# A change to a kernel

A Trainium2 kernel in raw Bass. Each change is traced through the code before it is run; then its result is given, and at the end why.

## The inputs

From the reference program:

~~~python
D_MODEL = 1024
BATCH = 1
SEQ = 256
DEPTH = 1
GRID_W = 64
NA_HEADS = 8
NA_HEAD_DIM = 64
NA_ROWS = 8
NA_COLS = 16
SWA_Q_HEADS = 8
SWA_KV_HEADS = 2
SWA_HEAD_DIM = 64
SWA_WINDOW = 128
SWA_BLOCK = 128
ROPE_THETA = 10000.0
N_EXPERTS = 32
TOP_K = 4
D_FF_EXPERT = 1024
SWIGLU_LIMIT = 7.0
SWIGLU_ALPHA = 1.702
EXPERT_BLOCK = 256
RMS_EPS = 1e-5
NA_WIDTH = NA_HEADS * NA_HEAD_DIM
SWA_Q_WIDTH = SWA_Q_HEADS * SWA_HEAD_DIM
SWA_KV_WIDTH = SWA_KV_HEADS * SWA_HEAD_DIM
IN_SIZES = (NA_WIDTH, NA_WIDTH, NA_WIDTH, SWA_Q_WIDTH, SWA_KV_WIDTH, SWA_KV_WIDTH, D_MODEL, D_MODEL)
D_IN = sum(IN_SIZES)
IN_SPLITS = tuple(int(v) for v in np.cumsum(IN_SIZES)[:-1])
kernel_name = 'hybrid_natten_swa_moe_encoder'
_drawn_inputs = setup_inputs
def setup_inputs(seed: int = 0) -> dict:
    key = jax.random.key(seed)
    ks = jax.random.split(key, 18)
    f32 = jnp.float32
    def nrm(k, shape, scale):
        return jax.random.normal(k, shape, f32) * scale
    return {
        'x': nrm(ks[0], (BATCH, SEQ, D_MODEL), 1.0),
        'norm1_g': 1.0 + nrm(ks[1], (DEPTH, D_MODEL), 0.02),
        'w_in': nrm(ks[2], (DEPTH, D_MODEL, D_IN), D_MODEL ** -0.5),
        'b_in': nrm(ks[3], (DEPTH, D_IN), 0.02),
        'na_rpb': nrm(ks[4], (DEPTH, NA_HEADS, 2 * NA_ROWS - 1, 2 * NA_COLS - 1), 0.5),
        'swa_sinks': nrm(ks[5], (DEPTH, SWA_Q_HEADS), 1.0),
        'w_up_a': nrm(ks[6], (DEPTH, NA_WIDTH, D_MODEL), NA_WIDTH ** -0.5),
        'w_up_b': nrm(ks[7], (DEPTH, SWA_Q_WIDTH, D_MODEL), SWA_Q_WIDTH ** -0.5),
        'w_out': nrm(ks[8], (DEPTH, D_MODEL, D_MODEL), D_MODEL ** -0.5),
        'norm2_g': 1.0 + nrm(ks[9], (DEPTH, D_MODEL), 0.02),
        'w_router': nrm(ks[10], (DEPTH, D_MODEL, N_EXPERTS), D_MODEL ** -0.5),
        'b_router': nrm(ks[11], (DEPTH, N_EXPERTS), 0.01),
        'w1': nrm(ks[12], (DEPTH, N_EXPERTS, D_MODEL, 2 * D_FF_EXPERT), D_MODEL ** -0.5),
        'b1': nrm(ks[13], (DEPTH, N_EXPERTS, 2 * D_FF_EXPERT), 0.02),
        'w2': nrm(ks[14], (DEPTH, N_EXPERTS, D_FF_EXPERT, D_MODEL), D_FF_EXPERT ** -0.5),
        'b2': nrm(ks[15], (DEPTH, N_EXPERTS, D_MODEL), 0.02),
        'final_g': 1.0 + nrm(ks[16], (D_MODEL,), 0.02),
    }
def setup_inputs(seed=0):
    import zlib
    import numpy as np
    out = dict(_drawn_inputs(seed))
    spreads = {}
    factors = {'swa_sinks': 64.0,
     'b1': 14.988,
     'b2': 17.365,
     'final_g': 23.39,
     'norm1_g': 3.84,
     'norm2_g': 4.646,
     'b_router': 5.13}
    for name, (base, spread) in spreads.items():
        noise = np.random.default_rng([zlib.crc32(name.encode()), seed]).standard_normal(out[name].shape)
        drawn = base * np.exp(spread * noise) if base else spread * noise
        out[name] = __import__('jax').numpy.asarray(drawn.astype(out[name].dtype))
    for name, factor in factors.items():
        out[name] = (out[name] * factor).astype(out[name].dtype)
    return out
~~~

## The kernel

This version passes the check below. Parts that the changes do not touch are left out, as marked.

~~~python
from contextlib import ExitStack
import numpy as np
import concourse.bass as bass
from concourse import mybir
F32 = mybir.dt.float32
BF16 = mybir.dt.bfloat16
I32 = mybir.dt.int32
ALU = mybir.AluOpType
ACT = mybir.ActivationFunctionType
AX = mybir.AxisListType
P = 128
D = 1024
T = 256
MT = T // P
KD = D // P
GRID_W, ROWS, NA_ROWS, NA_COLS = 64, 4, 8, 16
HEADS, DH = 8, 64
NA_W = HEADS * DH
KV_HEADS = 2
WINDOW = 128
THETA = 10000.0
E, TOPK, FF = 32, 4, 1024
LIMIT, ALPHA, EPS = 7.0, 1.702, 1e-5
D_IN = 3 * NA_W + NA_W + 2 * KV_HEADS * DH + 2 * D
SCALE = DH ** -0.5
CW = 256
SLOT_F = 2048
SLOTS = 12
N_IN = D_IN // CW
N_UP = 4
N_OUT = D // CW
PRE = N_IN + N_UP + N_OUT
PAIR_F = 2 * SLOT_F
PAIRS = SLOTS // 2
W1_CH, W2_CH = D // (2 * P), FF // (4 * P)
HELD = 10
HELD_EARLY = 6
CAP = 64
PARTS = 3
OVER = 16
OVER_MAX = T * TOPK // (CAP + 1)
NBC = E + OVER
DR = 6
RPB_W = 2 * NA_COLS - 1
# ... lines 45 to 51 stand in the diff
CONST = {}
_at = 0
for _n, _w in _W_KEPT + _W_ATTN:
    CONST[_n] = slice(_at, _at + _w)
    _at += _w
CONST_W = _at
def shape_constants():
    c = np.zeros((P, CONST_W), np.float32)
    half = DH // 2
# ... lines 61 to 78 left out
    col = i % GRID_W
    first = np.clip(col - NA_COLS // 2, 0, GRID_W - NA_COLS)[:, None]
# ... lines 81 to 85 left out
    c[:, CONST["swa_mask"]] = np.where(np.abs(k - q) <= WINDOW, 0.0, NEG).reshape(P, MT * T)
    c[:, CONST["before"]] = i[:, None] < i[None, :]
    c[:, CONST["slot"]] = i[None, :] % CAP
# ... lines 89 to 94 stand in the diff
        self.eng, self.sem, self.base, self.n = eng, sem, 0, 0
    def link(self, ins):
# ... lines 97 to 103 stand in the diff
            return ctx.enter_context(nc.sbuf_tensor(name, shape, dt))
        def sem(name):
            return ctx.enter_context(nc.semaphore(name))
        ring = sb("ring", [P, SLOTS, SLOT_F])
        cst = sb("cst", [P, KEPT_W])
        hT = sb("hT", [P, KD, T])
        h2 = hT[:].rearrange("p k t -> p (k t)").rearrange("p (m d) -> p m d", m=MT)
# ... lines 111 to 116 left out
            return arena[:, left[0] - n:left[0]]
# ... lines 118 to 133 stand in the diff
        kaT = cut(1024, 1024).rearrange("p (b t) -> p b t", t=T)
        oT = cut(2048, 2048).rearrange("p (b t) -> p b t", t=T)
        xg = cut(0, 512)
        xgT = cut(512, 512)
# ... lines 138 to 140 left out
        down_s = cut(3072, 512)
        scatT = cut(3584, 256)
        pick = cut(3840, 128).rearrange("p (m s) -> p m s", m=MT)
# ... lines 144 to 147 left out
        kraw = sb("kraw", [P, T])
# ... lines 149 to 156 left out
        b2_sb = tables[0:E, 0:D]
# ... lines 158 to 163 left out
        vec = sb("vec", [P, n_vec])
        gf_b = held[:, 0, 0:D]
        sink_b = sb("sink_b", [P, HEADS])
# ... lines 167 to 173 stand in the diff
        mx = sb("mx", [P, 2, 2])
# ... lines 175 to 181 stand in the diff
        neg_top = sb("neg_top", [P, MT])
        g_sum = sb("g_sum", [P, MT])
        above = sb("above", [P, MT, E])
        equal = sb("equal", [P, MT, E])
        nth = sb("nth", [P, MT, E])
        chosen = sb("chosen", [P, MT, E])
        place = sb("place", [P, MT, NBC])
        share = sb("share", [P, MT, NBC])
        is_exp = sb("is_exp", [PARTS * E, NBC])
        shareT, placeT = rtmp[0:E, 0, :], rtmp[0:E, 1, :]
# ... lines 192 to 194 left out
        over = sb("over", [E, OVER])
        ctrl = sb("ctrl", [1, OVER + 1], I32)
        b1_pick = sb("b1_pick", [PARTS * E, CAP], BF16)
        bank = ctx.enter_context(nc.psum_tensor("bank", [P, 8, 512], F32))
        quarter = lambda b: bank[:, b, :].rearrange("p (a t) -> p a t", t=P)
        half_ = lambda b: bank[:, b, :].rearrange("p (a t) -> p a t", t=T)
# ... lines 201 to 207 stand in the diff
        ident_landed, consts_landed, vec_landed = sem("ident_landed"), sem("consts_landed"), sem("vec_landed")
        kept_consts_landed, held_landed = sem("kept_consts_landed"), sem("held_landed")
# ... lines 210 to 212 left out
        route_landed, b1_landed, b2_landed = sem("route_landed"), sem("b1_landed"), sem("b2_landed")
        b1_split = sem("b1_split")
        landed = [sem(f"chunk_landed{n}") for n in range(SLOTS)]
        pair_landed = [sem(f"pair_landed{n}") for n in range(PAIRS)]
        chunk_used = sem("chunk_used")
        dve_step = sem("dve_step")
        pool_step = sem("pool_step")
        ones_set, ssq_act = sem("ones_set"), sem("ssq_act")
        msq_ready, rstd_ready = sem("msq_ready"), sem("rstd_ready")
        proj_read_dve, proj_read_act = sem("proj_read_dve"), sem("proj_read_act")
        masked_bias, rope_done, rope_ready = sem("masked_bias"), sem("rope_done"), sem("rope_ready")
# ... lines 224 to 231 stand in the diff
        tr_done, tr_ready, list_done, ctrl_ready = sem("tr_done"), sem("tr_ready"), sem("list_done"), sem("ctrl_ready")
        pick_ready, pick_g_ready, b1_pick_ready = sem("pick_ready"), sem("pick_g_ready"), sem("b1_pick_ready")
        xg_done, xg_ready, xgT_done, xgT_ready = sem("xg_done"), sem("xg_ready"), sem("xgT_done"), sem("xgT_ready")
# ... lines 235 to 241 stand in the diff
            if at.start < KEPT_W:
                return cst[:, at]
            return attn_cst[:, at.start - KEPT_W:at.stop - KEPT_W]
        def slot_of(chunk):
            return chunk % SLOTS
        def landings(chunk):
            return 16 * (chunk // SLOTS + 1)
# ... lines 249 to 254 left out
        BLK = W1_CH + W2_CH
# ... lines 256 to 263 left out
        LAST_PLAIN = TURN_C[-1]
# ... lines 265 to 273 stand in the diff
            return half_(BF)[:, 1, :] if (c, a) == (0, 1) else half_(c % 3)[:, a, :]
        block = ctx.enter_context(nc.Block())
        @block.sync
        def _(sp):
            for n, ks in enumerate(FIRST):
                cols = slice(ks.start * CW, ks.stop * CW)
                sp.dma_start(xT[:, ks, :], xT_in[:, ks, :]).then_inc(xT_landed[n], 16)
                sp.dma_start(ring[:, 0, cols], w_in[0][:, cols]).then_inc(first_landed[n] if n < 2 else landed[0], 16)
# ... lines 282 to 289 left out
            for n in range(1, PRE):
                if n >= SLOTS:
                    sp.wait_ge(chunk_used, n - SLOTS + 1)
                sp.dma_start(ring[:, slot_of(n), :], chunk_source(n)).then_inc(landed[slot_of(n)], 16)
                if n == 2:
                    sp.dma_start(attn_cst, consts[:, KEPT_W:]).then_inc(consts_landed, 16)
# ... lines 296 to 306 stand in the diff
                    sp.wait_ge(scores_done, UNITS)
                    for part in range(PARTS):
                        sp.dma_start(b1_raw[part * E:(part + 1) * E, :], b1[0]).then_inc(b1_landed, 16)
# ... lines 310 to 312 left out
            def load_held(first, last):
                for n in range(first, last):
                    sp.dma_start(held[:, n, :], pair_source(E - HELD + n, BLK - 1, slice(SLOT_F, PAIR_F))).then_inc(held_landed, 16)
            def load_expert(e, blk, has_held=False):
                for c in range(BLK):
                    cols = slice(0, SLOT_F if has_held and c == BLK - 1 else PAIR_F)
                    sp.wait_ge(chunk_used, used_before(blk, c))
                    sp.dma_start(pairs[:, pair_of(c), cols], pair_source(e, c, cols)).then_inc(pair_landed[c], 16)
            sp.wait_ge(o_ready, UNITS)
            load_held(0, HELD_EARLY)
# ... lines 323 to 333 stand in the diff
                load_expert(blk, blk, has_held=True)
            sp.wait_ge(chunk_used, PRE + (E - HELD + 1) * BLK)
            sp.dma_start(gf_b, bcast(final_g, 0, D)).then_inc(final_g_landed, 16)
            sp.wait_ge(ctrl_ready, 1)
# ... lines 338 to 350 left out
            sp.wait_ge(out_stored, 2 * 16 * MT)
        @block.gpsimd
        def _(pool):
            pool.memset(ones[:], 1.0).then_inc(ones_set, 1)
            pool.memset(minus_half[:], -0.5).then_inc(pool_step, 1)
            pool.wait_ge(pool_step, 1)
            def power(n, tiles, count):
                pool.wait_ge(msq_ready, count)
                pool.tensor_tensor(rstd[:, n, tiles], msq[:, n, tiles], minus_half[:, tiles], ALU.pow).then_inc(rstd_ready, 1)
# ... lines 360 to 362 left out
            for hd in range(HEADS):
                v = na_bias[:, hd, :].rearrange("p (a c) -> p a c", c=GRID_W)
# ... lines 365 to 375 stand in the diff
        def _(pe):
            def project_first():
                w = ring[:, 0, :].rearrange("p (k n) -> p k n", n=CW)
                for n, ks in enumerate(FIRST):
                    pe.wait_ge(first_landed[n] if n < 2 else landed[0], 16)
# ... lines 381 to 386 left out
                last.then_inc(chunk_used, 1)
            def sum_squares():
                pe.wait_ge(ones_set, 1)
                pe.wait_ge(sq_sum_ready, 1)
                for m in range(MT):
                    last = pe.matmul(bank[:, BQ, m:m + 1], sq_sum[:, m * P:(m + 1) * P], ones[:, 0:1], start=True, stop=True)
                last.then_inc(ssq_done, 1)
# ... lines 394 to 398 left out
            def project(c):
# ... lines 400 to 406 left out
                dst = half_(c % 3)
# ... lines 408 to 429 left out
            def scores(u):
# ... lines 431 to 437 left out
                for qt in range(MT):
                    for i in range(2):
                        rows = slice(DH * i, DH * i + DH)
# ... lines 441 to 458 left out
            def attend(u):
# ... lines 460 to 465 left out
                for kt in range(2):
                    for i in range(2):
                        col = (2 * pair + i) * DH if u < 4 else NA_W + pair // 2 * DH
# ... lines 469 to 496 left out
            for n in range(N_UP):
# ... lines 498 to 501 left out
                if n == 1:
                    pe.wait_ge(o_ready, UNITS)
                    pe.wait_ge(proj_read_act, N_IN - 2 - GATE_C)
                if n == 2:
                    pe.wait_ge(proj_read_act, N_IN - GATE_C)
                w = ring[:, slot_of(c), :].rearrange("p (k n) -> p k n", n=512)
                pe.wait_ge(landed[slot_of(c)], landings(c))
                for j in range(4):
                    for k in range(4):
# ... lines 511 to 574 stand in the diff
                        last = pe.matmul(bank[CAP * a:CAP * (a + 1), BX, :], pick[:, m, :],
                                         h2[:, m, a * 512:(a + 1) * 512], start=m == 0, stop=m == 1)
                last.then_inc(xg_done, 1)
            def turn(dst, src, n, done):
# ... lines 579 to 589 stand in the diff
                    pe.wait_ge(extra_ready, 1)
                    pe.matmul(bank[0:E, BH, 0:1], C("before")[0:E, 0:E], extra[:, 0:1],
# ... lines 592 to 598 left out
                if step == 2:
                    pe.wait_ge(tr_ready, 2)
                    for m in range(MT):
                        tok = slice(m * P, (m + 1) * P)
# ... lines 603 to 607 left out
                    pe.matmul(bank[0:1, BH, 5 * OVER:5 * OVER + 1], extra[:, 0:1], ones[0:E, 0:1],
                              start=True, stop=True).then_inc(list_done, 1)
            def scatter(closes=False):
# ... lines 611 to 617 stand in the diff
                if not closes:
                    last.then_inc(scatter_done, 1)
            parts = [(BG, 0), (BG, 1), (BU, 0), (BU, 1)]
# ... lines 621 to 628 left out
            def expert_block(b, first=False, half=None):
# ... lines 630 to 655 left out
                for f in range(FF // P):
# ... lines 657 to 662 left out
                    if f == TURN_F:
                        pe.wait_ge(xg_ready, b + 2)
# ... lines 665 to 670 left out
                    if f % 4 == 3:
                        last.then_inc(chunk_used, 1)
                if first:
                    pe.wait_ge(b2_landed, 16)
                    add_b2()
# ... lines 676 to 692 stand in the diff
            with pe.Fori(0, HELD) as i:
                expert_block(i + (E - HELD), half=i)
# ... lines 695 to 705 left out
        def _(dve):
            ch = Chain(dve, dve_step)
            def norm1():
# ... lines 709 to 721 left out
                    last = dve.tensor_scalar(diag[:, m, :], C("ident"), rstd[:, 0, m:m + 1], None, ALU.mult)
# ... lines 723 to 726 left out
                scale = kraw[:].rearrange("p (o t) -> p o t", o=1).to_broadcast([P, 2, T])
# ... lines 728 to 730 left out
            def read_projection(c):
                dve.wait_ge(chunk_used, c + 1)
                src = half_(c % 3)
                if c in (4, 5):
                    col = slice((c - 4) * CW, (c - 3) * CW)
# ... lines 736 to 816 left out
            dve.wait_ge(b1_landed, 16 * PARTS)
            mid, low = slice(E, 2 * E), slice(2 * E, 3 * E)
            ch.link(dve.tensor_copy(b1_parts, b1_raw))
            ch.link(dve.tensor_tensor(b1_raw, b1_raw, b1_parts, ALU.subtract))
            dve.tensor_copy(b1_parts[mid, :], b1_raw[mid, :])
# ... lines 822 to 827 stand in the diff
                ga, gb = gates[:, 4 * hf:4 * hf + 4, :], gates[:, KD + 4 * hf:KD + 4 * hf + 4, :]
                lifted = lambda b: bank[:, b:b + 2, :].rearrange("p b (a t) -> p (b a) t", t=T)
                dve.wait_ge(chunk_used, N_IN + 2 * hf + 1)
                dve.tensor_tensor(ga, ga, lifted(UPB[2 * hf]), ALU.mult)
# ... lines 832 to 859 stand in the diff
                last = dve.max(top8[:, m, :], logit[:, m, :])
            ch.link(last)
            dve.tensor_scalar(neg_top[:], top8[:, :, 0], -1.0, None, ALU.mult).then_inc(top_ready, 1)
# ... lines 863 to 866 left out
            for m in range(MT):
                last = dve.tensor_tensor_scan(nth[:, m, :], ones[:, 0:E], equal[:, m, :], n_gt[:, m:m + 1],
                                              ALU.mult, ALU.add)
            ch.link(last)
# ... lines 871 to 890 stand in the diff
            make_pick(bass.ds(0, 1))
            for part in range(PARTS):
                rows = slice(part * E, (part + 1) * E)
# ... lines 894 to 899 stand in the diff
            ch.link(dve.reciprocal(g_sum[:], g_sum[:]))
            inv = g_sum[:].rearrange("p (m o) -> p m o", o=1).to_broadcast([P, MT, E])
            ch.link(dve.tensor_tensor(share[:, :, 0:E], share[:, :, 0:E], inv, ALU.mult))
            def count_blocks():
# ... lines 904 to 909 left out
                dve.tensor_tensor(extra[:, 0:1], extra[:, 1:2], extra[:, 3:4], ALU.add).then_inc(extra_ready, 1)
# ... lines 911 to 913 left out
                ch.link(dve.tensor_scalar(from_j[:], C("over")[0:E, :], extra[:, 1:2], None, ALU.subtract))
# ... lines 915 to 931 left out
            def expert_block(b, first=False):
# ... lines 933 to 935 left out
                    last = dve.tensor_scalar(pick_g[:, m, :], C("slot"), place[:, m, one], share[:, m, one],
                                             ALU.is_equal, ALU.mult)
# ... lines 938 to 945 left out
                dve.wait_ge(chunk_used, b * BLK + PRE + W1_CH)
                dve.tensor_scalar(gate_s, bank[:, BG, :], LIMIT, None, ALU.min).then_inc(gate_ready, 1)
# ... lines 948 to 951 left out
                dve.tensor_tensor(hid, up_s, sig_s, ALU.mult).then_inc(hid_ready, 1)
# ... lines 953 to 958 stand in the diff
                assert ch.n == STEPS
            expert_block(0, first=True)
# ... lines 961 to 963 left out
            with dve.If(n_over > 0):
# ... lines 965 to 967 left out
                    dve.nop()
# ... lines 969 to 981 stand in the diff
            act.dma_start(vec[:], vec_in).then_inc(vec_landed, 16)
            act.dma_start(C("ident"), consts[:, CONST["ident"]]).then_inc(ident_landed, 16)
            act.dma_start(v_bias[:, 0:NA_W], bcast(b_in, 2 * NA_W, NA_W)).then_inc(attn_small_landed, 16)
            act.dma_start(v_bias[:, NA_W:], bcast(b_in, 4 * NA_W + P, P)).then_inc(attn_small_landed, 16)
            act.dma_start(sink_b[:], bcast(swa_sinks, 0, HEADS)).then_inc(attn_small_landed, 16)
            for n, ks in enumerate(FIRST):
                act.wait_ge(xT_landed[n], 16)
                act.activation(square[:, ks, :], xT[:, ks, :], ACT.Square).then_inc(square_done, 1)
# ... lines 990 to 1013 left out
            for c in range(N_IN + 1):
# ... lines 1015 to 1021 left out
                if c == LAST_PLAIN:
# ... lines 1023 to 1043 stand in the diff
            last.then_inc(top_exp, 1)
# ... lines 1045 to 1056 stand in the diff
                               ACT.Identity).then_inc(half_placed, 1)
            def expert_block(b):
                act.wait_ge(gate_ready, b + 1)
                act.activation(sig_s, gate_s, ACT.Sigmoid, scale=ALPHA).then_inc(sigm_ready, 1)
                copy_gathered(b + 1)
# ... lines 1062 to 1068 stand in the diff
            act.wait_ge(held_landed, 16 * HELD)
            with act.Fori(0, HELD) as i:
# ... lines 1071 to 1074 left out
            with act.If(n_over > 0):
                with act.Fori(0, OVER_MAX) as j:
                    with act.If(j < n_over):
                        expert_block(j + E)
                    act.nop()
# ... lines 1080 to 1086 stand in the diff
def tiles_of(inputs):
    def rows_and_columns(w, n, width):
# ... lines 1089 to 1100 left out
    vec = np.concatenate([np.asarray(inputs[n])[0] for n in ("b_in", "norm1_g", "norm2_g")])
# ... lines 1102 to 1108 left out
def kernel(**inputs):
    import concourse.bacc as bacc
    from concourse.bass_utils import run_bass_kernel_spmd
    nc = bacc.Bacc("TRN2", target_bir_lowering=False, num_devices=1, dynamic_dma_scratch_size=1024)
# ... lines 1113 to 1119 stand in the diff
    build_block(nc, *args, out)
    r = run_bass_kernel_spmd(nc, [arrays], core_ids=[0])
    return r.results[0]["out_0"]
~~~

## The check

Each version is built for the chip and then run in the instruction-level simulator with its race detector on. The run must end, and the outputs must be finite and agree with the reference within bounds. A version can fail by a data race, a semaphore race, a deadlock, NaN or inf, wrong values, a read of memory that it has not written, or a refusal by the build. The simulator fills memory that was never written with NaN and refuses most reads of bytes that still belong to an earlier tile.

## Change 1, to the kernel above

~~~diff
--- before.py
+++ after.py
@@ -45,7 +45,7 @@
 RPB = (2 * NA_ROWS - 1) * RPB_W
 NEG = -1.0e30
 FAR = 4096.0
-_W_KEPT = [("ident", P), ("before", P), ("slot", P), ("over", OVER), ("expert", 1), ("groups", PARTS * E)]
+_W_KEPT = [("ident", P), ("before", P), ("slot", P), ("over", OVER), ("expert", 1), ("groups", PARTS * E), ("fold", E)]
 _W_ATTN = [("rot", P), ("dup", 2 * P), ("dup_rot", 2 * P), ("cos", T), ("sin", T), ("na_mask", GRID_W),
            ("swa_mask", MT * T)]
 KEPT_W, ATTN_W = (sum(w for _, w in part) for part in (_W_KEPT, _W_ATTN))
@@ -89,6 +89,7 @@
     c[:, CONST["over"]] = np.arange(OVER)[None, :]
     c[:, CONST["expert"]] = i[:, None]
     c[:, CONST["groups"]] = i[:, None] == np.arange(PARTS * E)[None, :] % E
+    c[:, CONST["fold"]] = i[:, None] % E == np.arange(E)[None, :]
     return c
 class Chain:
     def __init__(self, eng, sem):
@@ -97,7 +98,7 @@
         ins.then_inc(self.sem, 1)
         self.n += 1
         self.eng.wait_ge(self.sem, self.base + self.n)
-def build_block(nc, consts, vec_in, xT_in, x_in, norm1_g, w_in, b_in, na_rpb, swa_sinks, w_up_a, w_up_b, w_out,
+def build_block(nc, consts, vec_in, xT_in, norm1_g, w_in, b_in, na_rpb, swa_sinks, w_up_a, w_up_b, w_out,
                 norm2_g, w_router, b_router, w1, b1, w2, b2, final_g, out):
     with ExitStack() as ctx:
         def sb(name, shape, dt=F32):
@@ -118,16 +119,13 @@
         def late_buf(n):
             right[0] -= n
             return arena[:, right[0]:right[0] + n]
-        x = late_buf(MT * D).rearrange("p (m d) -> p m d", m=MT)
-        g2_b = late_buf(D)
-        UNTIL_NORM2 = 2
+        xT = late_buf(KD * T).rearrange("p (k t) -> p k t", t=T)
         wr = late_buf(KD * E).rearrange("p (k e) -> p k e", e=E)
         gates = late_buf(2 * KD * T).rearrange("p (k t) -> p k t", t=T)
-        xT = x.rearrange("p m d -> p (m d)").rearrange("p (k t) -> p k t", t=T)
         xg1 = gates[:, 0:KD, :]
         square = hT
         merged = gates[:, 0:KD, :]
-        x2T = gates[:, KD:2 * KD, :]
+        x2_sq = gates[:, KD:2 * KD, :]
         work = sb("work", [P, 4224])
         cut = lambda a, n: work[:, a:a + n]
         qaT = cut(0, 1024).rearrange("p (b t) -> p b t", t=T)
@@ -167,7 +165,6 @@
         br_b = sb("br_b", [P, E])
         ones = sb("ones", [P, P])
         minus_half = sb("minus_half", [P, MT])
-        ssq_part = sb("ssq_part", [P, N_OUT, MT])
         ssq = sb("ssq", [P, 3, MT])
         msq = sb("msq", [P, 3, MT])
         rstd = sb("rstd", [P, 3, MT])
@@ -175,7 +172,7 @@
         neg_mx = sb("neg_mx", [P, 2, 2])
         den = sb("den", [P, 2, 2])
         e_sink = sb("e_sink", [P, 2, 2])
-        logT = kraw[0:E, :]
+        logT = kraw
         logit = sb("logit", [P, MT, E])
         top8 = sb("top8", [P, MT, 8])
         n_gt = sb("n_gt", [P, MT])
@@ -201,7 +198,6 @@
         rank_done = sem("rank_done")
         xT_landed = [sem(f"xT_landed{n}") for n in range(3)]
         first_landed = [sem(f"first_chunk_landed{n}") for n in range(2)]
-        x_landed = sem("x_landed")
         xg1_ready, square_done, sq_sum_ready = sem("xg1_ready"), sem("square_done"), sem("sq_sum_ready")
         ssq_done, diag_ready, scale_done = sem("ssq_done"), sem("diag_ready"), sem("scale_done")
         hT_scaled = sem("hT_scaled")
@@ -224,8 +220,9 @@
         scores_done, max_ready, exp_ready = sem("scores_done"), sem("max_ready"), sem("exp_ready")
         prob_ready, probT_done, probT_ready = sem("prob_ready"), sem("probT_done"), sem("probT_ready")
         o_done, o_ready, sig_ready = sem("o_done"), sem("o_ready"), sem("sig_ready")
-        merged_ready, x2_ready = sem("merged_ready"), sem("x2_ready")
-        h2_ready, x2T_done, x2T_ready = sem("h2_ready"), sem("x2T_done"), sem("x2T_ready")
+        merged_ready, out_block_done = sem("merged_ready"), sem("out_block_done")
+        x2T_ready, x2_sq_ready, x2_sum_ready = sem("x2T_ready"), sem("x2_sq_ready"), sem("x2_sum_ready")
+        x2_turned, x2n_ready, wr_ready, x2_ssq_done = sem("x2_turned"), sem("x2n_ready"), sem("wr_ready"), sem("x2_ssq_done")
         logT_done, logT_ready, log_done = sem("logT_done"), sem("logT_ready"), sem("log_done")
         top_ready, top_exp, chosen_ready, count_done = sem("top_ready"), sem("top_exp"), sem("chosen_ready"), sem("count_done")
         place_ready, extra_ready, start_done = sem("place_ready"), sem("extra_ready"), sem("start_done")
@@ -235,7 +232,6 @@
         gate_ready, sigm_ready, hid_ready = sem("gate_ready"), sem("sigm_ready"), sem("hid_ready")
         hidT_done, hidT_ready = sem("hidT_done"), sem("hidT_ready")
         scatT_done, scatT_ready, down_ready, scatter_done = sem("scatT_done"), sem("scatT_ready"), sem("down_ready"), sem("scatter_done")
-        sum_started = sem("sum_started")
         y_done, out_ready, out_stored = sem("y_done"), sem("out_ready"), sem("out_stored")
         def C(name):
             at = CONST[name]
@@ -265,9 +261,10 @@
         BS, BT, BO, BK = 3, 5, 7, 3
         BF, BQ, BR = 4, 6, 7
         UPB = [4, 2, 0, 6]
-        OUTB = [2, 3, 0, 1]
+        OUTB = [2, 3, 0]
         FIRST = [slice(0, 2), slice(2, 4), slice(4, KD)]
-        BG, BU, BX, BH = 4, 5, 6, 7
+        BG, BU, BX, BH = 0, 1, 2, 3
+        BY, LOG, LOGN, SSQ, RANK = 4, 1, 2, 0, 0
         def bcast(v, at, n):
             return bass.AP(v.tensor, at, [[0, P], [1, n]])
         def projected(c, a):
@@ -296,11 +293,7 @@
                     sp.dma_start(cst[:, P:], consts[:, P:KEPT_W]).then_inc(kept_consts_landed, 16)
                 if n == 3:
                     sp.dma_start(tables[:], na_rpb).then_inc(bias_landed, 16)
-                if n == SLOTS:
-                    sp.wait_ge(hT_scaled, KD)
-                    sp.dma_start(x, x_in[0].rearrange("(m p) d -> p m d", p=P)).then_inc(x_landed, 16)
                 if n == 8:
-                    sp.dma_start(g2_b, bcast(norm2_g, 0, D)).then_inc(route_landed, 16)
                     sp.dma_start(wr[:], w_router[0].rearrange("(k p) e -> p k e", p=P)).then_inc(route_landed, 16)
                     sp.dma_start(br_b[:], bcast(b_router, 0, E)).then_inc(route_landed, 16)
                 if n == PRE - 2:
@@ -323,11 +316,8 @@
             load_expert(0, 0)
             sp.wait_ge(b1_split, 1)
             sp.dma_start(b2_sb, b2[0]).then_inc(b2_landed, 16)
-            sp.wait_ge(logT_done, 1)
-            load_held(HELD_EARLY, HELD - UNTIL_NORM2)
-            sp.wait_ge(h2_ready, MT)
-            sp.wait_ge(sum_started, 1)
-            load_held(HELD - UNTIL_NORM2, HELD)
+            sp.wait_ge(x2_ssq_done, 1)
+            load_held(HELD_EARLY, HELD)
             with sp.Fori(1, E - HELD) as blk:
                 load_expert(blk, blk)
             with sp.Fori(E - HELD, E) as blk:
@@ -365,11 +355,6 @@
                 mask = C("na_mask").rearrange("p (o c) -> p o c", o=1).to_broadcast([P, DR, GRID_W])
                 pool.tensor_tensor(v, v, mask, ALU.add).then_inc(masked_bias, 1)
             power(1, slice(0, MT), 2)
-            pool.wait_ge(route_landed, 48)
-            pool.wait_ge(rstd_ready, 2)
-            pool.tensor_tensor(h2[:, 1, :], x[:, 1, :], g2_b, ALU.mult).then_inc(pool_step, 1)
-            pool.wait_ge(pool_step, 2)
-            pool.tensor_scalar(h2[:, 1, :], h2[:, 1, :], rstd[:, 1, 1:2], None, ALU.mult).then_inc(h2_ready, 1)
             power(2, slice(0, 1), 3)
             power(2, slice(1, 2), 4)
         @block.tensor
@@ -511,64 +496,70 @@
                         last = pe.matmul(half_(UPB[n] + j // 2)[:, j % 2, :], w[:, k, j * P:(j + 1) * P],
                                          oT[:, 4 * branch + k, :], start=k == 0, stop=k == 3)
                 last.then_inc(chunk_used, 1)
-            LOG = 7
-            def router(n):
-                pe.wait_ge(x2_ready, n + 1)
-                dst = half_(4 + n % 2)
-                if n >= 2:
-                    pe.wait_ge(x2T_ready, n - 1)
-                for j in range(2):
-                    for m in range(MT):
-                        last = pe.transpose(dst[:, j, m * P:(m + 1) * P], x[:, m, n * CW + j * P:n * CW + (j + 1) * P],
-                                            C("ident"))
-                last.then_inc(x2T_done, 1)
-            def router_product(n):
-                pe.wait_ge(x2T_ready, n + 1)
-                for k in range(2 * n, 2 * n + 2):
-                    last = pe.matmul(bank[0:E, LOG, 0:T], wr[:, k, :], x2T[:, k, :], start=k == 0, stop=k == KD - 1)
-                if n == N_OUT - 1:
+            def out_block(b, ks):
+                c = N_IN + N_UP + b // 2
+                w = ring[:, slot_of(c), :].rearrange("p (k n) -> p k n", n=CW)
+                if ks[0] == 0:
+                    pe.wait_ge(landed[slot_of(c)], landings(c))
+                    if b >= 3:
+                        pe.wait_ge(x2T_ready, b - 2)
+                for k in ks:
+                    if b < 3 and k in (0, 4):
+                        pe.wait_ge(merged_ready, 2 if b == 2 else k // 4 + 1)
+                    last = pe.matmul(half_(OUTB[b % 3])[:, 0, :], w[:, k, b % 2 * P:(b % 2 + 1) * P], merged[:, k, :],
+                                     start=k == 0, stop=k == KD - 1)
+                if ks[-1] == KD - 1:
+                    last.then_inc(chunk_used if b % 2 else out_block_done, 1)
+            def turn_x2(b):
+                pe.wait_ge(x2T_ready, b + 1)
+                for m in range(MT):
+                    last = pe.matmul(bank[:, BY + 2 * m + b // 4, b % 4 * P:(b % 4 + 1) * P], xT[:, b, m * P:(m + 1) * P],
+                                     C("ident"), start=b % 4 == 0, stop=False, skip_group_check=True)
+                if b % 4 == 3:
+                    last.then_inc(x2_turned, 1)
+            def router_product(half):
+                pe.wait_ge(wr_ready, 1)
+                pe.wait_ge(x2T_ready, 4 * half + 4)
+                for g in range(4):
+                    last = pe.matmul(bank[E * g:E * (g + 1), LOG, 0:T], wr[:, 4 * half + g, :], xT[:, 4 * half + g, :],
+                                     start=half == 0, stop=half == 1)
+                if half:
                     last.then_inc(logT_done, 1)
-            pe.wait_ge(route_landed, 48)
-            for n in range(N_OUT):
-                c = N_IN + N_UP + n
-                w = ring[:, slot_of(c), :].rearrange("p (k n) -> p k n", n=CW)
-                pe.wait_ge(landed[slot_of(c)], landings(c))
-                for m in range(MT):
-                    for k in range(KD):
-                        if k in (0, 4):
-                            pe.wait_ge(merged_ready, k // 4 + 1)
-                        last = pe.matmul(half_(OUTB[n])[:, m, :], merged[:, k, m * P:(m + 1) * P], w[:, k, :],
-                                         start=k == 0, stop=k == KD - 1)
-                last.then_inc(chunk_used, 1)
-                if n:
-                    router(n - 1)
-                if n > 1:
-                    router_product(n - 2)
-            router(N_OUT - 1)
-            router_product(N_OUT - 2)
-            router_product(N_OUT - 1)
-            def start_sum(m):
-                for a in range(2):
-                    last = pe.matmul(bank[:, 2 * m + a, :], C("ident"), x[:, m, a * 512:(a + 1) * 512],
-                                     start=True, stop=False, skip_group_check=True)
-                return last
+            first, second = list(range(0, 4)), list(range(4, KD))
+            out_block(0, first)
+            out_block(1, first)
+            out_block(0, second)
+            out_block(1, second)
+            for b in range(2, KD):
+                out_block(b, first + second)
+                turn_x2(b - 2)
+                if b == 5:
+                    router_product(0)
+            turn_x2(KD - 2)
+            router_product(1)
+            turn_x2(KD - 1)
+            pe.wait_ge(x2_sum_ready, 1)
+            pe.wait_ge(x2_sq_ready, KD)
+            for m in range(MT):
+                tok = slice(m * P, (m + 1) * P)
+                pe.matmul(bank[:, SSQ, m:m + 1], x2_sq[:, 0, tok], ones[:, 0:1], start=True, stop=False)
+                last = pe.matmul(bank[:, SSQ, m:m + 1], x2_sq[:, KD - 1, tok], ones[:, 0:1], start=False, stop=True)
+            last.then_inc(x2_ssq_done, 1)
+            pe.wait_ge(kept_consts_landed, 16)
             pe.wait_ge(logT_ready, 1)
             for m in range(MT):
-                last = pe.transpose(bank[:, 6, m * E:(m + 1) * E], logT[:, m * P:(m + 1) * P], C("ident")[0:E, 0:E])
+                last = pe.matmul(bank[:, LOGN, m * E:(m + 1) * E], logT[:, m * P:(m + 1) * P], C("fold"),
+                                 start=True, stop=True)
             last.then_inc(log_done, 1)
-            start_sum(0)
             pe.wait_ge(chosen_ready, 1)
-            pe.wait_ge(ones_set, 1)
-            pe.wait_ge(kept_consts_landed, 16)
-            pe.matmul(bank[:, 5, 0:E], C("before"), chosen[:, 0, :], start=True, stop=True)
-            pe.matmul(bank[:, 5, E:2 * E], ones[:], chosen[:, 0, :], start=True, stop=False)
-            last = pe.matmul(bank[:, 5, E:2 * E], C("before"), chosen[:, 1, :], start=False, stop=True)
+            pe.matmul(bank[:, RANK, 0:E], C("before"), chosen[:, 0, :], start=True, stop=True)
+            pe.matmul(bank[:, RANK, E:2 * E], ones[:], chosen[:, 0, :], start=True, stop=False)
+            last = pe.matmul(bank[:, RANK, E:2 * E], C("before"), chosen[:, 1, :], start=False, stop=True)
             last.then_inc(rank_done, 1)
             for m in range(MT):
-                last = pe.matmul(bank[0:E, 7, 0:1], chosen[:, m, :], ones[:, 0:1],
+                last = pe.matmul(bank[0:E, BH, 0:1], chosen[:, m, :], ones[:, 0:1],
                                  start=m == 0, stop=m == 1)
             last.then_inc(count_done, 1)
-            start_sum(1).then_inc(sum_started, 1)
             def gather():
                 for m in range(MT):
                     for a in range(2):
@@ -579,11 +570,17 @@
                 for j in range(n):
                     last = pe.transpose(quarter(dst)[:, j, :], src(j), C("ident"))
                 last.then_inc(done, 1)
+            def gather_turned():
+                for k in range(KD):
+                    for m in range(MT):
+                        last = pe.matmul(quarter(BX)[:, k % 4, k // 4 * CAP:(k // 4 + 1) * CAP], h2[:, m, k * P:(k + 1) * P],
+                                         pick[:, m, :], start=m == 0, stop=m == 1)
+                last.then_inc(xgT_done, 1)
             turn_gathered = lambda: turn(BX, lambda j: xg[:, j * P:(j + 1) * P], 4, xgT_done)
             def add_b2():
                 for m in range(MT):
                     for a in range(2):
-                        pe.matmul(bank[:, 2 * m + a, :], shareT[:, m * P:(m + 1) * P], b2_sb[:, a * 512:(a + 1) * 512],
+                        pe.matmul(bank[:, BY + 2 * m + a, :], shareT[:, m * P:(m + 1) * P], b2_sb[:, a * 512:(a + 1) * 512],
                                   start=False, stop=False, skip_group_check=True)
             def list_blocks(step):
                 if step == 0:
@@ -611,7 +608,7 @@
                 for m in range(MT):
                     for a in range(2):
                         rows = slice(CAP * a, CAP * (a + 1))
-                        last = pe.matmul(bank[:, 2 * m + a, :], scatT[rows, m * P:(m + 1) * P], down_s[rows, :],
+                        last = pe.matmul(bank[:, BY + 2 * m + a, :], scatT[rows, m * P:(m + 1) * P], down_s[rows, :],
                                          start=False, stop=closes, skip_group_check=True)
                     if closes:
                         last.then_inc(y_done, 1)
@@ -676,17 +673,16 @@
             def add_b2():
                 for m in range(MT):
                     for a in range(2):
-                        pe.matmul(bank[:, 2 * m + a, :], shareT[:, m * P:(m + 1) * P], b2_sb[:, a * 512:(a + 1) * 512],
+                        pe.matmul(bank[:, BY + 2 * m + a, :], shareT[:, m * P:(m + 1) * P], b2_sb[:, a * 512:(a + 1) * 512],
                                   start=False, stop=False, skip_group_check=True)
             pe.sem_inc(scatT_done, 1)
             pe.sem_inc(scatter_done, 1)
+            pe.sem_inc(xg_done, 1)
             pe.wait_ge(pick_ready, 1)
-            pe.wait_ge(h2_ready, MT)
-            gather()
+            pe.wait_ge(x2n_ready, MT)
+            gather_turned()
             pe.wait_ge(b1_split, 1)
             add_b1(0)
-            pe.wait_ge(xg_ready, 1)
-            turn_gathered()
             expert_block(0, first=True)
             with pe.Fori(1, E - HELD) as b:
                 expert_block(b)
@@ -822,6 +818,9 @@
             ch.link(dve.tensor_copy(b1_parts[low, :], b1_raw[low, :]))
             ch.link(dve.tensor_tensor(b1_raw[low, :], b1_raw[low, :], b1_parts[low, :], ALU.subtract))
             dve.tensor_copy(b1_parts[low, :], b1_raw[low, :]).then_inc(b1_split, 1)
+            dve.wait_ge(route_landed, 32)
+            g2 = vec[:, D_IN // P + KD:D_IN // P + 2 * KD].rearrange("p (k o) -> p k o", o=1)
+            dve.tensor_tensor(wr, wr, g2.to_broadcast([P, KD, E]), ALU.mult).then_inc(wr_ready, 1)
             dve.wait_ge(sig_ready, 1)
             dve.wait_ge(proj_read_act, N_IN - GATE_C)
             for hf in range(2):
@@ -832,28 +831,26 @@
                 dve.wait_ge(chunk_used, N_IN + 2 * hf + 2)
                 ch.link(dve.tensor_tensor(gb, gb, lifted(UPB[2 * hf + 1]), ALU.mult))
                 dve.tensor_tensor(ga, ga, gb, ALU.add).then_inc(merged_ready, 1)
-            for n in range(N_OUT):
-                xs = x[:, :, n * CW:(n + 1) * CW]
-                if n == 0:
-                    dve.wait_ge(x_landed, 16)
-                dve.wait_ge(chunk_used, N_IN + N_UP + n + 1)
-                dve.tensor_tensor(xs, xs, half_(OUTB[n]), ALU.add).then_inc(x2_ready, 1)
-            dve.wait_ge(x2T_done, N_OUT)
-            dve.wait_ge(x2T_ready, N_OUT - 1)
-            for k in range(KD - 2, KD):
-                g2 = D_IN // P + KD + k
-                last = dve.tensor_scalar(x2T[:, k, :], half_(4 + (N_OUT - 1) % 2)[:, k % 2, :], vec[:, g2:g2 + 1], None, ALU.mult)
-            last.then_inc(x2T_ready, 1)
-            dve.wait_ge(ssq_act, 1)
-            ch.link(dve.tensor_reduce(ssq[:, 1, :], ssq_part[:].rearrange("p n m -> p m n"), AX.X, ALU.add))
-            dve.tensor_scalar(msq[:, 1, :], ssq[:, 1, :], 1.0 / D, EPS, ALU.mult, ALU.add).then_inc(msq_ready, 1)
-            dve.wait_ge(route_landed, 48)
+            def sum_squares(b):
+                dve.wait_ge(x2_sq_ready, b + 1)
+                return dve.tensor_tensor(x2_sq[:, 0, :], x2_sq[:, 0, :], x2_sq[:, b, :], ALU.add)
+            for b in range(KD):
+                if b % 2:
+                    dve.wait_ge(chunk_used, N_IN + N_UP + b // 2 + 1)
+                else:
+                    dve.wait_ge(out_block_done, b // 2 + 1)
+                dve.tensor_tensor(xT[:, b, :], xT[:, b, :], half_(OUTB[b % 3])[:, 0, :], ALU.add).then_inc(x2T_ready, 1)
+                if 2 <= b < KD - 1:
+                    ch.link(sum_squares(b - 1))
+            sum_squares(KD - 2).then_inc(x2_sum_ready, 1)
             dve.wait_ge(logT_done, 1)
-            dve.tensor_copy(logT, bank[0:E, 7, 0:T]).then_inc(logT_ready, 1)
+            dve.tensor_copy(logT[:], bank[:, LOG, 0:T]).then_inc(logT_ready, 1)
+            dve.wait_ge(x2_ssq_done, 1)
+            dve.tensor_scalar(msq[:, 1, :], bank[:, SSQ, 0:MT], 1.0 / D, EPS, ALU.mult, ALU.add).then_inc(msq_ready, 1)
             dve.wait_ge(rstd_ready, 2)
             dve.wait_ge(log_done, 1)
             for m in range(MT):
-                last = dve.scalar_tensor_tensor(out=logit[:, m, :], in0=bank[:, 6, m * E:(m + 1) * E],
+                last = dve.scalar_tensor_tensor(out=logit[:, m, :], in0=bank[:, LOGN, m * E:(m + 1) * E],
                                                 scalar=rstd[:, 1, m:m + 1], in1=br_b[:], op0=ALU.mult, op1=ALU.add)
             ch.link(last)
             for m in range(MT):
@@ -871,20 +868,17 @@
             ch.link(dve.scalar_tensor_tensor(out=equal[:], in0=nth[:], scalar=float(TOPK), in1=equal[:],
                                              op0=ALU.is_le, op1=ALU.mult))
             dve.tensor_tensor(chosen[:], above[:], equal[:], ALU.add).then_inc(chosen_ready, 1)
-            dve.scalar_tensor_tensor(out=h2[:, 0, :], in0=x[:, 0, :], scalar=rstd[:, 1, 0:1], in1=g2_b,
-                                     op0=ALU.mult, op1=ALU.mult).then_inc(h2_ready, 1)
-            dve.memset(place[:, :, E:NBC], -1.0)
             dve.wait_ge(chosen_ready, 1)
+            ch.link(dve.tensor_scalar(place[:, :, 0:E], chosen[:], 1.0, FAR, ALU.subtract, ALU.mult))
             dve.wait_ge(rank_done, 1)
-            rank = bank[:, 5, 0:MT * E].rearrange("p (m e) -> p m e", m=MT)
-            ch.link(dve.scalar_tensor_tensor(out=place[:, :, 0:E], in0=rank, scalar=FAR, in1=chosen[:],
-                                             op0=ALU.add, op1=ALU.mult))
-            dve.tensor_scalar(place[:, :, 0:E], place[:, :, 0:E], -FAR, None, ALU.add).then_inc(place_ready, 1)
+            rank = bank[:, RANK, 0:MT * E].rearrange("p (m e) -> p m e", m=MT)
+            dve.tensor_tensor(place[:, :, 0:E], rank, place[:, :, 0:E], ALU.add).then_inc(place_ready, 1)
             dve.wait_ge(place_ready, 1)
             dve.wait_ge(kept_consts_landed, 16)
             def make_pick(col):
                 for m in range(MT):
-                    last = dve.tensor_scalar(pick[:, m, :], C("slot")[:, 0:CAP], place[:, m, col], None, ALU.is_equal)
+                    last = dve.tensor_scalar(pick[:, m, :], C("slot")[:, 0:CAP], place[:, m, col], rstd[:, 1, m:m + 1],
+                                             ALU.is_equal, ALU.mult)
                 last.then_inc(pick_ready, 1)
             def make_b1_pick(col):
                 dve.tensor_copy(b1_pick[:], is_exp[:, col].to_broadcast([PARTS * E, CAP])).then_inc(b1_pick_ready, 1)
@@ -894,6 +888,16 @@
                 last = dve.tensor_copy(is_exp[rows, 0:E], C("ident")[rows, rows])
             ch.link(last)
             make_b1_pick(bass.ds(0, 1))
+            def scale_gathered(b):
+                dve.wait_ge(xgT_done, b + 1)
+                g2 = vec[:, D_IN // P + KD:D_IN // P + 2 * KD].rearrange("p (a j) -> p j a", a=2)
+                for a in range(2):
+                    cols = lambda v: v.rearrange("p (j a s) -> p j a s", j=4, a=2)[:, :, a, :]
+                    last = dve.tensor_tensor(cols(xgT), cols(bank[:, BX, :]),
+                                             g2[:, :, a:a + 1].to_broadcast([P, 4, CAP]), ALU.mult)
+                last.then_inc(xgT_ready, 1)
+            scale_gathered(0)
+            dve.memset(place[:, :, E:NBC], -1.0)
             dve.wait_ge(top_exp, 1)
             ch.link(dve.tensor_tensor(share[:, :, 0:E], share[:, :, 0:E], chosen[:], ALU.mult))
             ch.link(dve.tensor_reduce(g_sum[:], share[:, :, 0:E], AX.X, ALU.add))
@@ -953,6 +957,7 @@
                 make_b1_pick(nxt)
                 dve.wait_ge(hidT_done, b + 1)
                 dve.tensor_copy(hidT, bank[:, BH, :]).then_inc(hidT_ready, 1)
+                scale_gathered(b + 1)
                 dve.wait_ge(chunk_used, b * BLK + PRE + BLK)
                 dve.wait_ge(scatter_done, b + 1)
                 dve.tensor_copy(down_s, bank[:, BH, :]).then_inc(down_ready, 1)
@@ -969,13 +974,13 @@
                 dve.nop()
             dve.wait_ge(final_g_landed, 16)
             for m in range(MT):
-                dve.wait_ge(ssq_act, 2 + m)
+                dve.wait_ge(ssq_act, 1 + m)
                 dve.tensor_scalar(msq[:, 2, m:m + 1], ssq[:, 2, m:m + 1], 1.0 / D, EPS,
                                   ALU.mult, ALU.add).then_inc(msq_ready, 1)
                 dve.wait_ge(rstd_ready, 3 + m)
                 for a in range(2):
                     cols = slice(a * 512, (a + 1) * 512)
-                    dve.scalar_tensor_tensor(out=h2[:, m, cols], in0=bank[:, 2 * m + a, :], scalar=rstd[:, 2, m:m + 1],
+                    dve.scalar_tensor_tensor(out=h2[:, m, cols], in0=bank[:, BY + 2 * m + a, :], scalar=rstd[:, 2, m:m + 1],
                                              in1=gf_b[:, cols], op0=ALU.mult, op1=ALU.mult).then_inc(out_ready, 1)
         @block.scalar
         def _(act):
@@ -1023,21 +1028,17 @@
                     act.wait_ge(proj_read_act, c - GATE_C)
                     n = 2 * (c - GATE_C)
                     act.activation(gates[:, 0:n, :], gates[:, 0:n, :], ACT.Sigmoid).then_inc(sig_ready, 1)
-            g2 = D_IN // P + KD
-            for n in range(N_OUT):
-                act.wait_ge(x2_ready, n + 1)
+            def copy_x2(a):
+                act.wait_ge(x2_turned, a + 1)
                 for m in range(MT):
-                    last = act.activation(h2[:, m, n * CW:(n + 1) * CW], x[:, m, n * CW:(n + 1) * CW], ACT.Square,
-                                          accum_out=ssq_part[:, n, m:m + 1])
-                if n == N_OUT - 1:
-                    last.then_inc(ssq_act, 1)
-                    break
-                act.wait_ge(x2T_done, n + 1)
-                for j in range(2):
-                    k = 2 * n + j
-                    last = act.activation(x2T[:, k, :], half_(4 + n % 2)[:, j, :], ACT.Identity,
-                                          scale=vec[:, g2 + k:g2 + k + 1])
-                last.then_inc(x2T_ready, 1)
+                    last = act.activation(h2[:, m, a * 512:(a + 1) * 512], bank[:, BY + 2 * m + a, :], ACT.Identity)
+                last.then_inc(x2n_ready, 1)
+            for b in range(KD):
+                act.wait_ge(x2T_ready, b + 1)
+                act.activation(x2_sq[:, b, :], xT[:, b, :], ACT.Square).then_inc(x2_sq_ready, 1)
+                if b == 5:
+                    copy_x2(0)
+            copy_x2(1)
             act.wait_ge(top_ready, 1)
             for m in range(MT):
                 last = act.activation(share[:, m, 0:E], logit[:, m, :], ACT.Exp, bias=neg_top[:, m:m + 1])
@@ -1045,12 +1046,8 @@
             def copy_gathered(b):
                 act.wait_ge(xg_done, b + 1)
                 act.activation(xg, bank[:, BX, :], ACT.Identity).then_inc(xg_ready, 1)
-            def copy_gatheredT(b):
-                act.wait_ge(xgT_done, b + 1)
-                act.activation(xgT, bank[:, BX, :], ACT.Identity).then_inc(xgT_ready, 1)
             act.sem_inc(scatT_ready, 1)
-            copy_gathered(0)
-            copy_gatheredT(0)
+            act.sem_inc(xg_ready, 1)
             def place_held(i):
                 act.wait_ge(chunk_used, (i + (E - HELD)) * BLK + PRE)
                 act.activation(pairs[:, pair_of(BLK - 1), SLOT_F:], held[:, bass.ds(i, 1), :].rearrange("p s n -> p (s n)"),
@@ -1062,7 +1059,6 @@
                 act.wait_ge(scatT_done, b + 2)
                 act.wait_ge(scatter_done, b + 1)
                 act.activation(scatT, bank[:, BU, 0:T], ACT.Identity).then_inc(scatT_ready, 1)
-                copy_gatheredT(b + 1)
             expert_block(0)
             with act.Fori(1, E - HELD) as b:
                 expert_block(b)
@@ -1080,7 +1076,7 @@
                 act.nop()
             for m in range(MT):
                 act.wait_ge(y_done, m + 1)
-                act.activation(h2[:, m, :], bank[:, 2 * m:2 * m + 2, :].rearrange("p b n -> p (b n)"), ACT.Square,
+                act.activation(h2[:, m, :], bank[:, BY + 2 * m:BY + 2 * m + 2, :].rearrange("p b n -> p (b n)"), ACT.Square,
                                accum_out=ssq[:, 2, m:m + 1]).then_inc(ssq_act, 1)
 _INS = ["x", "norm1_g", "w_in", "b_in", "na_rpb", "swa_sinks", "w_up_a", "w_up_b", "w_out", "norm2_g",
         "w_router", "b_router", "w1", "b1", "w2", "b2", "final_g"]
@@ -1113,7 +1109,7 @@
     arrays, args = {}, []
     tiled = tiles_of(inputs)
     for name, a in [("consts", shape_constants())] + [(n, np.ascontiguousarray(tiled[n] if n in tiled else inputs[n]))
-                                                           for n in ["vec", "xT"] + _INS]:
+                                                           for n in ["vec", "xT"] + _INS[1:]]:
         arrays[f"in_{name}"] = a
         args.append(nc.dram_tensor(f"in_{name}", a.shape, mybir.dt.from_np(a.dtype), kind="ExternalInput").ap())
     out = nc.dram_tensor("out_0", (1, T, D), F32, kind="ExternalOutput").ap()
~~~

### Trace

1. Hunks in order.
 - Constants: "fold" [P,E] joins the kept block; `x_in` leaves the arguments.
 - Arena: x and `g2_b` go; `xT` stays alive; `x2_sq` = `gates[:, KD:]`; `ssq_part` goes; `logT` becomes all of `kraw`.
 - Semaphores: `x_landed`, `x2_ready`, `h2_ready`, `x2T_done`, `sum_started` go; `out_block_done`, `x2_sq_ready`, `x2_sum_ready`, `x2_turned`, `x2n_ready`, `wr_ready`, `x2_ssq_done` come.
 - Banks: OUTB [2,3,0]; BG,BU,BX,BH = 0..3; BY = 4; LOG 1, LOGN 2, SSQ and RANK 0.
 - SP: no x or g2 load; one late `load_held` after `x2_ssq_done`.
 - Pool: h2 work removed.
 - PE: transposed out-projection, `turn_x2`, split router, folded logits, `gather_turned`.
 - DVE: wr times g2, residual add in xT, square sums, place, pick times rstd, `scale_gathered`.
 - ACT: squares, `copy_x2`, no `copy_gatheredT`; `ssq_act` counts shift by one.

2. Out blocks and banks. With `UPB = [4, 2, 0, 6]`, hf=0 reads banks 4,5,2,3 before `merged_ready` 1, and hf=1 reads 0,1,6,7 before 2. Blocks 0 and 1 write banks 2 and 3 after a wait of 1, and take k=4 after 2. Block 2 writes bank 0 after 2. Block 3 returns to bank 2 after `x2T_ready` >= 1; block 4 to bank 3 after 2; block 7 to bank 3 after 5, which is block 4's read. Each previous reader is the DVE add that increments that semaphore or, for blocks 0 to 2, a DVE multiply ahead of that add, so every reuse is ordered.

3. Completion counts. Even b increments `out_block_done` (1,2,3,4 for b=0,2,4,6), odd b increments `chunk_used` to 22..25. DVE waits `b // 2 + 1` and `N_IN + N_UP + b // 2 + 1`. The split calls for blocks 0 and 1 increment only where `ks[-1] == KD - 1`. The counts match SP's chunk accounting: both readers of a chunk precede its increment on PE, which completes matmuls in order.

4. Is the value right? The output is w columns by tokens, [128 dims, 256], the layout of `xT[:, b, :]`, so the add in place is the transposed residual. The old x load overwrote xT only after hT was made; the printed norm1 lines read xT into `square` and use a separate `xg1`, though the line writing `xg1` is left out.

5. `turn_x2`: banks 4+2m+b//4, columns (b%4)*128. b=0 and b=4 clear a bank's bits; later quarters find clear bits and overwrite, as the Trainium skill says on the PSUM page. After b=3 and b=7 all 512 columns have their bits set, so `add_b2` and `scatter` with `start=False` add to x2. ACT's `copy_x2(0)` reads banks 4 and 6 while PE goes on in 5 and 7. Later writes into 4..7 come after `pe.wait_ge(x2n_ready, MT)`, which both copies satisfy.

6. Can this knot up? ACT at b=5 posts its square, then waits for `x2_turned` 1, from `turn_x2(3)` after block 5 on PE. Block 5 needs `x2T_ready` 3. DVE b=6 needs `x2_sq_ready` 6, posted before that copy. The final `sum_squares(6)` needs 7, after the copy. In this stretch PE waits on no ACT semaphore directly before its `x2_sq_ready` wait, and the squares that `turn_x2(3)` needs through DVE are posted before that copy. No cycle. Sums 1..5 are linked, 6 increments `x2_sum_ready`, and PE adds slice 0 to slice 7: all eight are counted.

7. Router. Four groups in bank 1 lie at partitions 0, 32, 64, 96; first_mm clears per bank and quadrant, so the groups opened by half 0 survive each other, and half 1 accumulates. wr was scaled by DVE after `route_landed` 32 (two DMAs now) and PE waits `wr_ready`. The fold matmul sums partitions 32g+e to e; its constant is waited by `kept_consts_landed`. LOGN bank 2 last held block 6, whose read is behind `x2T_ready` 8. SSQ and RANK share bank 0: DVE's msq read precedes `chosen_ready`. Count in bank 3 follows block 7's read.

8. Held loads. xT, wr and gates take 6400 floats where 7424 stood. Their last readers are PE turns and products, ACT squares and DVE sums; all precede the matmul incrementing `x2_ssq_done`, through PE order or `x2_sum_ready` and `x2_sq_ready`. The single late load is therefore safe wherever the slots 6..9 fall. SBUF grows by 32 floats and loses 8 per partition; the total cannot be formed.

9. First gather. `quarter(BX)[:, k % 4, k // 4 * CAP:...]` puts dim block k=4a+j in quarter j, half a, the layout that `turn_gathered` produces. The g2 view "p (a j) -> p j a" has the same index. rstd enters through pick, after `rstd_ready` 2, so the product is x2*rstd*g2. `pick_g` is separate and carries no rstd. One PSUM input and one SBUF input is legal on VectorE.

10. Place. Chosen gives rank, others rank-4096, at most about -3840; no slot 0..63 matches. The -1 memset of the overflow columns now comes after `scale_gathered(0)`, before the links of the share stage, so later writers on DVE follow it.

11. Block loop. `xg_done` is 1 from `sem_inc`, `xg_ready` 1 likewise, `xgT_done` 1 from `gather_turned`; block b's waits of b+2 then line up. DVE's `scale_gathered(b + 1)` sits after `hidT_ready`; PE's turn comes at TURN_F of the down loop, which follows hidT, and before the block's last `chunk_used`. ACT's `copy_gathered(b + 1)` precedes it, fed by DVE's earlier pick. No cycle. xgT is rewritten only after the turn, behind the up-projection's reads. PE's wait on `xgT_ready` is in left-out lines.

12. Tail: `ssq_act` is now 1 and 2, waits `1 + m`; y reads use BY. Pool's `msq_ready` counts 2, 3, 4 hold. DVE's read of the count bank is left out; the old write named bank 7, also the old BH, so that reader cannot be checked here. `STEPS` counts links per block, and `scale_gathered` adds none.

13. Weighing: no printed line yields a fault. The riskiest new access is ACT's read of banks 4..7 between PE's turns and PE's accumulation, closed by `pe.wait_ge(x2n_ready, MT)`. The residual doubt is an unseen bank literal or alias. The forecast is a pass.

Verdict before the run: it passes the check (chance of passing: 79 in 100).

### Result

The version passed the check. It also gave the right result on a Trainium2 chip.

## Why change 1 passed

A near version deadlocked:

~~~text
DeadlockException: Deadlock detected!
simulate(): machine quiescent with 9 timeline(s) still parked — deadlock:
  The program has branches, so an instruction said to be still to come may never run.
  Core 0: DVE is stuck at I-2119 (TensorScalarPtr, kernel.py:978): ssq_act (Sem148) is 2 and must be >= 3. Everything found on this core that adds to it has run; ACT I-2356 (Activation, kernel.py:1079) is the last in program order.
  Core 0: SP is stuck at I-347 (DMACopy, kernel.py:339): out_ready (Sem205) is 2 and must be >= 3. DVE I-2121 (TensorScalarPtr, kernel.py:983) would add 1, but comes 1 instruction after I-2119, where DVE is stuck; 1 more instruction would add to it.
[cut]
~~~

From that version to this one:

~~~diff
--- before.py
+++ after.py
@@ -975,5 +975,5 @@
             dve.wait_ge(final_g_landed, 16)
             for m in range(MT):
-                dve.wait_ge(ssq_act, 2 + m)
+                dve.wait_ge(ssq_act, 1 + m)
                 dve.tensor_scalar(msq[:, 2, m:m + 1], ssq[:, 2, m:m + 1], 1.0 / D, EPS,
                                   ALU.mult, ALU.add).then_inc(msq_ready, 1)
~~~

The place where the near version breaks is the count of `ssq_act`. Before the change ACT raised it three times: once at the end of the norm2 squares (`last.then_inc(ssq_act, 1)` under `if n == N_OUT - 1`) and once for each of the `MT` = 2 final squares. DVE consumed the first with `dve.wait_ge(ssq_act, 1)`, and the tail waited for 2 and 3.

The change replaces the norm2 loop by one that signals `x2_sq_ready`, so only the two final squares still raise `ssq_act`, to 1 and 2. The line that keeps it right is `dve.wait_ge(ssq_act, 1 + m)`. It also keeps each `ssq` column behind the square that writes it.

The near version differs only there, with `2 + m`. At m = 0 it needs 2 and goes on after both squares; the two halves raise `out_ready` to 2. At m = 1 it needs 3. The message matches: DVE stuck at I-2119 with `ssq_act` "is 2 and must be >= 3", ACT I-2356 the last adder, and SP I-347 waiting for `out_ready` 3 behind it. In the earlier kernel the norm2 increment supplied the third count.

The rule comes from the code's counts and the message: a wait's threshold cannot exceed the total of all the increments that the program makes to that semaphore.

The trace in hindsight. The forecast was right. Step 12 decided the point that the near version breaks: "`ssq_act` is now 1 and 2, waits `1 + m`". Recounted, the two final squares give exactly 2 increments and the waits are 1 and 2. Steps 4, 11 and 12 leaned on left-out lines: the writer of `xg1`, the body of the expert block on PE with its `xgT_ready` wait, and the reader of the count bank. The simulator pass settles those for its own rules, and the chip run gave the right result.

To carry over. When a change removes a stage that incremented a semaphore still used later, recount every remaining increment and either shift each later threshold by the number removed or make up the count, as `sem_inc` does here for `xg_done` and `xg_ready`.
